# A change to a kernel

A Trainium2 kernel in raw Bass. Each change is traced through the code before it is run; then its result is given, and at the end why.

## The inputs

From the reference program:

~~~python
D_MODEL = 1024
BATCH = 1
SEQ = 512
DEPTH = 1
DEC_BATCH = 1
DEC_SEQ = 32
PAST_LEN = 256
CHUNK = 64
Q_BLOCK = 128
HG_HEADS = 4
HG_KDIM = 128
HG_VDIM = 128
HG_WIDTH = HG_HEADS * HG_KDIM
FOX_HEADS = 8
FOX_HEAD_DIM = 64
FOX_WIDTH = FOX_HEADS * FOX_HEAD_DIM
MIX_WIDTH = HG_WIDTH + FOX_WIDTH
IN_SPLITS = [HG_WIDTH, 2 * HG_WIDTH, 3 * HG_WIDTH, 4 * HG_WIDTH,
             4 * HG_WIDTH + FOX_WIDTH, 4 * HG_WIDTH + 2 * FOX_WIDTH, 4 * HG_WIDTH + 3 * FOX_WIDTH]
IN_COLS = 4 * HG_WIDTH + 3 * FOX_WIDTH + FOX_HEADS
N_EXPERTS = 16
N_GROUPS = 4
EXPERTS_PER_GROUP = N_EXPERTS // N_GROUPS
TOP_K = 2
D_EXPERT = 512
N_MOD = 6
FOX_F_BIAS_INIT = 3.0
EPS = 1e-6
kernel_name = 'hybrid_hgrn2_fox_moe_stream_step'
_drawn_inputs = setup_inputs
def setup_inputs(seed: int = 0) -> dict:
    key = jax.random.key(seed)
    ks = jax.random.split(key, 24)
    f32 = jnp.float32
    def nrm(k, shape, scale=1.0):
        return jax.random.normal(k, shape, f32) * scale
    d_in = D_MODEL ** -0.5
    return {
        'x_prompt': nrm(ks[0], (BATCH, SEQ, D_MODEL)),
        'x_sample': nrm(ks[1], (DEC_BATCH, DEC_SEQ, D_MODEL)),
        'cache_fox_k': nrm(ks[2], (DEPTH, DEC_BATCH, PAST_LEN, FOX_HEADS, FOX_HEAD_DIM)),
        'cache_fox_v': nrm(ks[3], (DEPTH, DEC_BATCH, PAST_LEN, FOX_HEADS, FOX_HEAD_DIM)),
        'cache_fox_logf': jax.nn.log_sigmoid(FOX_F_BIAS_INIT + nrm(ks[4], (DEPTH, DEC_BATCH, PAST_LEN, FOX_HEADS))),
        'state_hgrn': nrm(ks[5], (DEPTH, DEC_BATCH, HG_HEADS, HG_KDIM, HG_VDIM), 0.5),
        'c_prompt': nrm(ks[6], (BATCH, D_MODEL)),
        'c_sample': nrm(ks[7], (DEC_BATCH, D_MODEL)),
        'norm_mix_gain': 1.0 + nrm(ks[8], (DEPTH, D_MODEL), 0.02),
        'norm_ffn_gain': 1.0 + nrm(ks[9], (DEPTH, D_MODEL), 0.02),
        'w_ada': nrm(ks[10], (DEPTH, D_MODEL, N_MOD * D_MODEL), 0.5 * d_in),
        'b_ada': nrm(ks[11], (DEPTH, N_MOD * D_MODEL), 0.02),
        'w_in': nrm(ks[12], (DEPTH, D_MODEL, IN_COLS), d_in),
        'hg_lower_bounds': nrm(ks[13], (DEPTH, HG_WIDTH), 0.1),
        'hg_norm_gain': 1.0 + nrm(ks[14], (DEPTH, HG_WIDTH), 0.02),
        'fox_f_bias': FOX_F_BIAS_INIT + nrm(ks[15], (DEPTH, FOX_HEADS), 0.1),
        'fox_out_gain': 1.0 + nrm(ks[16], (DEPTH, FOX_WIDTH), 0.02),
        'w_out': nrm(ks[17], (DEPTH, MIX_WIDTH, D_MODEL), MIX_WIDTH ** -0.5),
        'w_router': nrm(ks[18], (D_MODEL, N_EXPERTS), d_in),
        'b_router': nrm(ks[19], (N_EXPERTS,), 0.01),
        'w_exp_gate': nrm(ks[20], (DEPTH, N_EXPERTS, D_MODEL, D_EXPERT), d_in),
        'w_exp_up': nrm(ks[21], (DEPTH, N_EXPERTS, D_MODEL, D_EXPERT), d_in),
        'w_exp_down': nrm(ks[22], (DEPTH, N_EXPERTS, D_EXPERT, D_MODEL), D_EXPERT ** -0.5),
        'final_norm_gain': 1.0 + nrm(ks[23], (D_MODEL,), 0.02),
    }
def setup_inputs(seed=0):
    import zlib
    import numpy as np
    out = dict(_drawn_inputs(seed))
    spreads = {}
    factors = {'state_hgrn': 8.0,
     'hg_norm_gain': 28.959,
     'fox_out_gain': 16.862,
     'final_norm_gain': 8.467,
     'norm_ffn_gain': 4.035}
    for name, (base, spread) in spreads.items():
        noise = np.random.default_rng([zlib.crc32(name.encode()), seed]).standard_normal(out[name].shape)
        drawn = base * np.exp(spread * noise) if base else spread * noise
        out[name] = jnp.asarray(drawn.astype(out[name].dtype))
    for name, factor in factors.items():
        out[name] = (out[name] * factor).astype(out[name].dtype)
    return out
~~~

## The kernel

This version passes the check below. Parts that the changes do not touch are left out, as marked.

~~~python
from contextlib import ExitStack
import concourse.bass as bass
from concourse import mybir
F32 = mybir.dt.float32
I32 = mybir.dt.int32
ALU = mybir.AluOpType
ACT = mybir.ActivationFunctionType
AX = mybir.AxisListType
P = 128
D = 1024
KT = D // P
SEQ, NDEC, PAST = 512, 32, 256
TOK = SEQ + NDEC
HALF = TOK // 2
NTILE = 5
ROWS = [P] * 4 + [NDEC]
HGH, HW = 4, 512
FH, FD = 8, 64
# ... lines 19 to 21 left out
ET = 64
CAPT = (TOK + ET - 1) // ET
MAXT = NE + 2 * TOK // ET
EPS = 1e-6
SLOT = 2048
# ... lines 27 to 30 left out
def levels(n):
    return [i for i, half in enumerate(LEVELS) if 2 * half <= n]
def bcast(ap, parts):
    return ap.partition_broadcast(parts)
def build(nc, a, out):
    ctx = ExitStack()
    with ctx:
        def sb(name, shape, dt=F32):
            return ctx.enter_context(nc.sbuf_tensor(name, shape, dt))
        def sem(name):
            return ctx.enter_context(nc.semaphore(name))
        W = sb("weights", [P, 12 * SLOT])
        x = sb("x", [P, NTILE, D])
        hT = sb("hT", [P, KT, TOK])
        R = sb("R", [P, 18560])
        ident = sb("ident", [P, P])
        cpad = sb("cpad", [P, KT, 32])
        st = sb("stats", [P, 160])
        bank = [ctx.enter_context(nc.psum_tensor(f"bank{i}", [P, 512], F32)) for i in range(8)]
        def view(t, off, *shape):
            n = 1
            for s in shape:
                n *= s
            v = t[:, off:off + n]
            if len(shape) == 2:
                v = v.rearrange("p (a b) -> p a b", b=shape[1])
            if len(shape) == 3:
                v = v.rearrange("p (a b c) -> p a b c", b=shape[1], c=shape[2])
            return v
        hflat = hT[:, :, :].rearrange("p k t -> p (k t)")
        WA = 8 * SLOT
# ... lines 62 to 66 left out
        v_fox = view(R, 11648, NTILE, HW)
        fqT = view(R, 14208, 4, TOK)
        fkT = view(R, 16384, 4, TOK)
        foxo = v_hg
# ... lines 71 to 78 left out
        kET = view(W, WA + 5120, HGH, P)
        att6 = view(W, WA + 6144, 2, 6, 32)
        attd = view(W, WA + 6528, HGH, 32)
        S = view(W, WA + 6656, HGH, P)
        hgain = view(W, WA + 7168, HW)
        lmask = view(W, WA + 7680, 6, 32)
        ip, it, ix = (view(W, WA + 6144 + 32 * n, 32).bitcast(I32) for n in range(3))
        mgt, mxf, mtmp = (view(W, WA + 6240 + 32 * n, 32) for n in range(3))
        h1 = [view(W, WA, D), view(W, WA + D, D)]
        fr = view(W, WA, TOK)
        ex = view(W, WA + 544, TOK)
        lg = view(W, WA + 1088, TOK)
        fkt = [view(W, WA + 1632, HW), view(W, WA + 2144, HW)]
        cf = view(W, WA + 3584, 800)
        msb = view(W, WA + 4608, HW)
        badd = view(W, WA + 5120, HW)
        ssel = view(W, WA + 2656, 800)
        lfo = view(W, WA + 3456, NTILE, FH)
        lpast = view(W, WA + 3496, 2, FH)
        fbias = view(W, WA + 3512, 1)
        crow = view(R, 5120, P)
        modT = view(R, 5248, 2, 2 * KT)
        gainT = view(R, 5280, KT)
        ckB = view(W, WA, FH, SEQ)
        ckS = view(W, 4 * SLOT, FH, PAST + NDEC)
        fgain = view(W, 4 * SLOT + 2304, HW)
        kc = view(hflat, 0, 2, HW)
# ... lines 106 to 116 stand in the diff
        wrt = view(R, 5776, KT, NE)
        gt = [view(W, WA + 3072, 512), view(W, WA + 3584, 512)]
        h2 = [view(R, 6528 + n * D, D) for n in range(NTILE)]
        h2T = [view(W, WA + 6144, KT, P), view(W, WA + 7168, KT, P)]
        def dram(name, shape, dt=F32):
            return nc.dram_tensor(name, shape, dt, kind="Internal").ap()
        mod_d = dram("mod_d", (2, 6 * D))
        ck_d = dram("ck_d", (FH, SEQ))
        cks_d = dram("cks_d", (FH, PAST + NDEC))
        h2_d = dram("h2_d", (TOK, D))
        y_d = dram("y_d", (2 * TOK, D))
        plan, where = [], {}
        def grp(name, b, eng):
            where[name] = len(plan)
            plan.append((name, b, eng))
# ... lines 132 to 148 left out
        for i in range(NTILE):
            grp(f"fk{i}", 4 + i % 2, "act")
            if i:
                grp(f"fkT{i - 1}", 6, "dve")
# ... lines 153 to 157 left out
        schedule = [("fv", i) for i in range(NTILE)] + [("fq", h, c) for h in range(4) for c in range(2)]
        for step, after in reversed(list(zip(range(-1, NTILE), (1, 4, 6, 8, 10, 11)))):
            schedule.insert(after + 1, ("hgrn", step))
        schedule.insert(1, ("lfT",))
        for item in schedule:
# ... lines 163 to 166 left out
            elif item[0] == "fq":
                grp(f"fq{item[1]}{item[2]}", 6 + (item[2] + 1) % 2, "act")
            else:
                i = item[1]
                if i + 1 < NTILE:
                    if i + 1 < 4:
                        grp(f"L{i + 1}", 0, "dve")
                    grp(f"Da{i + 1}", 1, "dve")
                    grp(f"Db{i + 1}", 2, "dve")
                if i >= 0:
                    grp(f"kT{i}", 3, "act")
# ... lines 178 to 195 stand in the diff
            grp(f"m{i}1", (1, 3)[i % 2], "dve")
        for i in range(NTILE):
            for c in range(2 if i < 4 else 1):
                grp(f"y{i}{c}", 4 + (2 * i + c) % 4, "dve")
# ... lines 200 to 210 left out
        rank, before, last = {}, {}, {}
        count = {"act": 0, "dve": 0}
        for name, b, eng in plan:
            count[eng] += 1
            rank[name] = (eng, count[eng])
            before[name] = last.get(b)
            last[b] = name
        def filled(eng, name):
            eng.wait_ge(pe_done, where[name] + 1)
        def taken(eng, name):
            who, n = rank[name]
            eng.wait_ge(read_out[who], n)
        order = {"act": [], "dve": []}
        def read(eng, name, ins):
            assert rank[name] == (eng, len(order[eng]) + 1), name
            order[eng].append(name)
            ins.then_inc(read_out[eng], 1)
# ... lines 228 to 253 left out
        s_cache = sem("caches_in")
# ... lines 255 to 257 left out
        s_ke = sem("end_exponents")
        s_le = sem("level_exps")
        s_zero = sem("attention_zeroed")
        s_xm = sem("level_operands_ready")
# ... lines 262 to 268 stand in the diff
        s_fo = sem("fox_out_ready")
        s_mod1 = sem("mod12_in")
        s_x2 = sem("x2_half_ready")
        s_x2q = sem("x2_squares_summed")
# ... lines 273 to 287 left out
        def vlink(dve, ins):
            steps["dve"] += 1
            ins.then_inc(s_dv, 1)
            dve.wait_ge(s_dv, steps["dve"])
        def alink(act, ins):
            steps["act"] += 1
            ins.then_inc(s_ac, 1)
            act.wait_ge(s_ac, steps["act"])
        def plink(pool, ins):
            steps["pool"] += 1
            ins.then_inc(s_pl, 1)
            pool.wait_ge(s_pl, steps["pool"])
        def both(eng, pair):
            eng.wait_ge(pair[0], 48)
            eng.wait_ge(pair[1], 32)
# ... lines 303 to 410 left out
        def load_piece(sp, par, place, e, piece, two_before):
# ... lines 412 to 414 left out
            src = (wg, wu, wd)[piece // 2][:, bass.ds(e, 1), :, :].rearrange("p o k f -> p (o k) f")
            ks = dst.shape[1] // 2
            ks = slice((piece % 2) * ks, (piece % 2 + 1) * ks)
            sp.dma_start(dst[:, ks, :], src[:, ks, :]).then_inc(s_we[par][place % 2], 16)
        def load_x(sp):
            for i in range(4):
                sp.dma_start(x[:, i, :], a["x_prompt"][0, i * P:(i + 1) * P, :]).then_inc(s_x[i], 16)
            sp.dma_start(x[0:NDEC, 4, :], a["x_sample"][0]).then_inc(s_x[4], 16)
        @block.sync
        def _(sp):
# ... lines 425 to 429 left out
            for name, _, _ in ring:
# ... lines 431 to 444 left out
                else:
                    sp.dma_start(wslot(name, HW), w_in[:, :, cols[name]:cols[name] + HW]).then_inc(s_w[s], 16)
# ... lines 447 to 470 left out
            def next_expert(par, e, uses):
                done = sp.value_load(base_i[0:1, bass.ds(e - 2, 1)], min_val=1, max_val=MAXT)
                for piece in range(6):
# ... lines 474 to 479 left out
                    if piece < 2:
                        before = (s_we[par - 1][piece], uses * 48 + 48 if par else uses * 48)
                    else:
                        before = (s_we[par][piece % 2], uses * 48 + 16 * (piece // 2))
# ... lines 484 to 491 left out
            def load_y(i):
                n = ROWS[i]
                sp.dma_start(ya[i][0:n, :], y_d[i * P:i * P + n, :]).then_inc(s_ya[i], 16)
                sp.dma_start(yb[i][0:n, :], y_d[TOK + i * P:TOK + i * P + n, :]).then_inc(s_ya[i], 16)
# ... lines 496 to 508 left out
        def _(pool):
# ... lines 510 to 532 left out
            pool.dma_start(wff, w_in[:, :, FF:FF + FH]).then_inc(s_small, 16)
# ... lines 534 to 537 left out
            for h in range(HGH):
                taken(pool, f"hq{h}1")
                g.tensor_scalar(qs[:, h, :], qs[:, h, :], float(P) ** -0.5, None, ALU.mult).then_inc(s_qs, 1)
# ... lines 541 to 570 left out
            pool.dma_start(out["fox_logf_sample"][0, 0], lfo[0:NDEC, 4, :]).then_inc(s_lout, 16)
            pool.dma_start(ck_d, cf[0:8, 0:SEQ]).then_inc(s_ckw, 16)
            pool.dma_start(cks_d, cf[0:8, SEQ:SEQ + PAST + NDEC]).then_inc(s_ckw, 16)
# ... lines 574 to 578 left out
            pool.dma_start(ckB.rearrange("p h t -> p (h t)"), bcast(ck_d.rearrange("h t -> (h t)"), P)).then_inc(s_ckr, 16)
            for i in range(3):
                taken(pool, f"fv{i}")
                pool.dma_start(vout[i * P:(i + 1) * P, :] if i < 4 else vous, v_fox[0:ROWS[i], i, :]).then_inc(s_vout, 16)
            filled(pool, "Db1")
            exponents(3)
            for i in range(3, NTILE):
                taken(pool, f"fv{i}")
                pool.dma_start(vout[i * P:(i + 1) * P, :] if i < 4 else vous, v_fox[0:ROWS[i], i, :]).then_inc(s_vout, 16)
            filled(pool, "fv4")
            pool.dma_start(ckS[0:NDEC].rearrange("p h t -> p (h t)"),
                           bcast(cks_d.rearrange("h t -> (h t)"), NDEC)).then_inc(s_ckr, 16)
            pool.dma_start(fgain, bcast(a["fox_out_gain"][0], P)).then_inc(s_ckr, 16)
            filled(pool, "Db2")
            exponents(4)
            def mask_future(q):
                blk = ckB[:, :, q * P:(q + 1) * P] if q < 4 else ckS[0:NDEC, :, PAST:]
                g.affine_select(blk, blk, [[0, FH], [-1, ROWS[q]]], ALU.is_ge, NEG, base=0,
# ... lines 597 to 617 stand in the diff
            for gi in range(2):
                n = P if gi == 0 else NDEC
                pool.dma_start(mod1[0:n, gi, :], bcast(mod_d[gi, SLOT:2 * SLOT], n)).then_inc(s_mod1, 16)
                pool.dma_start(mod2[0:n, gi, :], bcast(mod_d[gi, 4 * D:5 * D], n)).then_inc(s_mod1, 16)
            pool.dma_start(ngain, bcast(a["norm_ffn_gain"][0], P)).then_inc(s_mod1, 16)
# ... lines 623 to 629 stand in the diff
            plink(pool, g.memset(tri, 1.0))
            g.affine_select(tri, tri, [[1, P]], ALU.is_gt, 0.0, base=0, channel_multiplier=-1)
            g.memset(msk6[:, NTILE, :], 0.0)
            plink(pool, g.memset(before4, 1.0))
            g.affine_select(before4, before4, [[1, EPG], [-1, EPG]], ALU.is_gt, 0.0, base=0, channel_multiplier=0)
            g.iota(iota_r, [[1, ET]], base=0, channel_multiplier=0, allow_small_or_imprecise_dtypes=True)
            g.iota(iota_t, [[1, MAXT + 2]], base=0, channel_multiplier=0, allow_small_or_imprecise_dtypes=True)
            for c in range(2):
                g.iota(entry[:, c * NTILE:(c + 1) * NTILE, 0], [[P, NTILE]], base=0, channel_multiplier=1,
                       allow_small_or_imprecise_dtypes=True)
                ins = g.iota(entry[:, c * NTILE:(c + 1) * NTILE, 1], [[P, NTILE]], base=(c - 8) * TOK, channel_multiplier=1,
                             allow_small_or_imprecise_dtypes=True)
            ins.then_inc(s_rc, 1)
            def residual(i):
                n = ROWS[i]
                pool.wait_ge(s_x[i], 32)
                for c in range(2):
                    taken(pool, f"y{i}{c if i < 4 else 0}")
                    xs = x[0:n, i, c * 512:(c + 1) * 512]
                    g.tensor_tensor(xs, xs, gt[c][0:n, :], ALU.add).then_inc(s_x2, 1)
            def shift_h2(i):
                n, gi = ROWS[i], i // 4
                pool.wait_ge(s_h2a, i + 1)
                g.tensor_tensor(h2[i][0:n, :], h2[i][0:n, :], mod1[0:n, gi, D:2 * D], ALU.add).then_inc(s_h2, 1)
# ... lines 654 to 661 left out
            pool.dma_start(h2_d[SEQ:TOK, :], h2[4][0:NDEC, :]).then_inc(s_h2w[0], 16)
# ... lines 663 to 696 left out
            for i in range(NTILE):
                n = ROWS[i]
                pool.wait_ge(s_gated, i + 1)
                g.tensor_tensor(x[0:n, i, :], x[0:n, i, :], ya[i][0:n, :], ALU.add).then_inc(s_comb, 1)
        @block.scalar
        def _(act):
            A = nc.scalar
# ... lines 704 to 709 left out
            for i in range(NTILE):
# ... lines 711 to 714 left out
                A.activation(h1[0][0:n, :], x[0:n, i, :], ACT.Square, accum_out=st[0:n, i:i + 1]).then_inc(s_ss, 1)
# ... lines 716 to 723 left out
            for k in range(4):
                for gi, ts in ((0, slice(0, SEQ)), (1, slice(SEQ, TOK))):
                    ins = A.activation(hT[:, k, ts], hT[:, k, ts], ACT.Identity, bias=modT[:, gi, k:k + 1],
                                       scale=modT[:, gi, KT + k:KT + k + 1])
# ... lines 728 to 742 left out
            for h in range(HGH):
# ... lines 744 to 746 left out
                A.activation(ex, ex, ACT.Ln, bias=1.0).then_inc(s_ln, 1)
                act.wait_ge(s_kx, h + 1)
                A.activation(kk[:, h, :], fr, ACT.Exp).then_inc(s_kk, 1)
# ... lines 750 to 763 left out
            def exp_levels(i):
                n = ROWS[i]
                for lv in levels(n):
                    seen["lv"] += 1
                    act.wait_ge(s_lv, seen["lv"])
                    A.activation(X[i % 2][:, lv, :, 0:n], X[i % 2][:, lv, :, 0:n], ACT.Exp).then_inc(s_le, 1)
            def exp_ends(i):
                n = ROWS[i]
                act.wait_ge(s_ke, i + 1)
                A.activation(E[i % 2][:, :, 0:n], bb[:, :, i * P:i * P + n], ACT.Exp).then_inc(s_le, 1)
                A.activation(kE[i % 2][:, :, 0:n], kE[i % 2][:, :, 0:n], ACT.Exp).then_inc(s_le, 1)
            taken(act, "ff1")
            alink(act, A.activation(ssel[0:8, 0:TOK], cf[0:8, 0:TOK], ACT.Abs))
            alink(act, A.activation(ssel[0:8, 0:TOK], ssel[0:8, 0:TOK], ACT.Exp, scale=-1.0))
            A.activation(ssel[0:8, 0:TOK], ssel[0:8, 0:TOK], ACT.Ln, bias=1.0).then_inc(s_ln, 1)
# ... lines 779 to 781 left out
            for item in schedule:
                if item[0] == "fq":
                    h, c = item[1:]
                    filled(act, f"fq{h}{c}")
                    read("act", f"fq{h}{c}", A.copy(fqT[:, h, c * HALF:(c + 1) * HALF],
                                                    bank[6 + (c + 1) % 2][:, 0:HALF]))
                if item[0] == "hgrn":
                    i = item[1]
                    if i >= 0:
# ... lines 791 to 794 left out
                        read("act", f"kT{i}", A.copy(kET[0:n], bank[3][0:n, :].rearrange("p (h k) -> p h k", h=HGH)))
# ... lines 796 to 798 left out
                        for h in range(HGH):
                            A.activation(squares[0:n, h, :], bank[4][0:n, h * P:(h + 1) * P],
                                         ACT.Square, accum_out=st[0:n, 10 + 4 * i + h:11 + 4 * i + h]).then_inc(s_sq, 1)
                    if i + 2 < NTILE:
                        exp_ends(i + 2)
# ... lines 804 to 846 stand in the diff
                n = ROWS[i]
                act.wait_ge(s_x2, 2 * i + 2)
                A.activation(h2[i][0:n, :], x[0:n, i, :], ACT.Square, accum_out=st[0:n, 90 + i:91 + i]).then_inc(s_x2q, 1)
            def h2_turned(i):
# ... lines 851 to 853 left out
                for c in range(2):
                    filled(act, f"r{i}{c}")
                    read("act", f"r{i}{c}", A.copy(h2T[i % 2][:, 4 * c:4 * c + 4, 0:n],
# ... lines 857 to 864 left out
            A.activation(prb, prb, ACT.Exp).then_inc(s_lex, 1)
            def xt_low():
                A.copy(XT[:, 0:4, :], bank[0][:, 0:4 * ET].rearrange("p (k t) -> p k t", k=4)).then_inc(s_xta, 1)
# ... lines 868 to 872 left out
            def silu(t, c):
                act.wait_ge(s_gu, t * 2 + (c + 1))
                A.activation(hs[ET:2 * ET, c * 256:(c + 1) * 256], bank[2 + c][0:ET, 0:256], ACT.Silu).then_inc(s_sil, 1)
            def y_low(t):
                act.wait_ge(s_yd, t)
                act.wait_ge(s_yst, t * 16)
                A.copy(ysb[0:ET, 0:512], bank[6][0:ET, :]).then_inc(s_yea, 1)
# ... lines 880 to 890 left out
            def gate_a(i):
                n = ROWS[i]
                act.wait_ge(s_ya[i], 32)
                A.activation(ya[i][0:n, :], ya[i][0:n, :], ACT.Copy, scale=gA[0:n, i:i + 1]).then_inc(s_ga, 1)
# ... lines 895 to 897 left out
            for i in range(NTILE):
# ... lines 899 to 904 left out
                A.activation(jk[0:n, :], x[0:n, i, :], ACT.Square, accum_out=st[0:n, 100 + i:101 + i]).then_inc(s_fsq, 1)
        def route(dve, V):
# ... lines 907 to 971 left out
            tb = bank[5][0:ET, 0:2 * (MAXT + 2)].rearrange("p (t c) -> p t c", c=2)
# ... lines 973 to 988 left out
        def _(dve):
# ... lines 990 to 1017 left out
            for i in range(NTILE):
# ... lines 1019 to 1021 left out
                V.tensor_scalar(h1[i % 2][0:n, :], x[0:n, i, :], st[0:n, 5 + i:6 + i], None, ALU.mult).then_inc(s_h1, 1)
# ... lines 1023 to 1084 left out
            def operands(i):
                n, t0 = ROWS[i], i * P
                for lv in levels(n):
                    H = LEVELS[lv]
                    known["le"] += 1
                    dve.wait_ge(s_le, known["le"])
# ... lines 1091 to 1095 left out
            def end_operands(i):
                n, t0 = ROWS[i], i * P
                known["le"] += 2
                dve.wait_ge(s_le, known["le"])
# ... lines 1100 to 1109 left out
            V.scalar_tensor_tensor(lf[0:8, SEQ + PAST:], cf[0:8, SEQ:TOK], 0.0, ssel[0:8, SEQ:TOK], ALU.min, ALU.subtract).then_inc(s_lf, 1)
# ... lines 1111 to 1113 left out
            V.tensor_scalar(cf[0:8, :], cf[0:8, :], -float(FD) ** 0.5, None, ALU.mult).then_inc(s_cf, 1)
# ... lines 1115 to 1122 left out
            def attention(i):
# ... lines 1124 to 1131 left out
                for c, nm in enumerate(("Da", "Db")):
                    filled(dve, f"{nm}{i}")
                    src = bank[1 + c][0:n, 0:384].rearrange("p (h l t) -> p h l t", h=2, l=6)
# ... lines 1135 to 1159 left out
            for item in schedule:
                if item[0] == "lfT":
                    filled(dve, "lfT")
                    vlink(dve, V.tensor_copy(lfo[:, 0:4, :], bank[3][:, 0:32].rearrange("p (a b) -> p a b", a=4)))
                    read("dve", "lfT", V.tensor_copy(lfo[0:NDEC, 4, :], bank[3][0:NDEC, 32:40]))
                if item[0] == "fv":
# ... lines 1166 to 1168 left out
                    if i < 4:
                        read("dve", f"fv{i}", V.tensor_copy(v_fox[:, i, :], b[:, :]))
                    else:
                        for j in range(4):
                            ins = V.tensor_copy(v_fox[0:NDEC, 4, j * P:(j + 1) * P], b[32 * j:32 * j + 32, 0:P])
                        read("dve", f"fv{i}", ins)
# ... lines 1175 to 1182 left out
                    if 0 < i + 2 < NTILE:
                        end_exponents(i + 2)
                        end_operands(i + 2)
            dve.wait_ge(s_ckr, 48)
# ... lines 1187 to 1215 stand in the diff
                n, c = ROWS[i], 85 + QT.index(i)
                V.scalar_tensor_tensor(foxo[0:n, i, :], foxo[0:n, i, :], st[0:n, c:c + 1], fgain[0:n, :], ALU.mult, ALU.mult).then_inc(s_fo, 1)
            for i in range(NTILE):
                n = ROWS[i]
                filled(dve, f"m{i}1")
                read("dve", f"m{i}1", V.tensor_copy(hT[:, 4:8, i * P:i * P + n],
                                                    bank[(1, 3)[i % 2]][:, :].rearrange("p (k t) -> p k t", k=4)[:, :, 0:n]))
            dve.wait_ge(s_mod1, 80)
            for gi in range(2):
                n = P if gi == 0 else NDEC
                sc = mod2[0:n, gi, :]
                ins = V.scalar_tensor_tensor(sc, sc, 1.0, ngain[0:n, :], ALU.add, ALU.mult)
            vlink(dve, ins)
            def scale_h2(i):
                n, gi = ROWS[i], i // 4
                dve.wait_ge(s_x2q, i + 1)
                rstd(st[0:n, 95 + i:96 + i], st[0:n, 90 + i:91 + i], D)
                V.scalar_tensor_tensor(h2[i][0:n, :], x[0:n, i, :], st[0:n, 95 + i:96 + i], mod2[0:n, gi, :],
                                       ALU.mult, ALU.mult).then_inc(s_h2a, 1)
            for i in range(4):
                for c in range(2):
# ... lines 1237 to 1239 left out
                    read("dve", f"y{i}{c}", V.tensor_tensor(gt[c], bank[4 + (2 * i + c) % 4][:, :],
# ... lines 1241 to 1251 left out
            for c in range(2):
                xs = x[0:NDEC, 4, c * 512:(c + 1) * 512]
                V.tensor_tensor(xs, xs, gt[c][0:NDEC, :], ALU.add).then_inc(s_x2, 1)
# ... lines 1255 to 1257 left out
            V.tensor_tensor(h2[4][0:NDEC, :], h2[4][0:NDEC, :], mod1[0:NDEC, 1, D:2 * D], ALU.add).then_inc(s_h2s, 1)
# ... lines 1259 to 1293 left out
            def combine(i):
# ... lines 1295 to 1297 left out
                vlink(dve, V.scalar_tensor_tensor(A_, B_, gB[0:n, i:i + 1], A_, ALU.mult, ALU.add))
                V.tensor_tensor(A_, A_, gateF[0:n, gi, :], ALU.mult).then_inc(s_gated, 1)
            def roots(first, stop):
                dve.wait_ge(s_fsq, stop)
                rstd(st[:, 105 + first:105 + stop], st[:, 100 + first:100 + stop], D)
            def normalise(i):
                n = ROWS[i]
                V.scalar_tensor_tensor(ya[i][0:n, :], x[0:n, i, :], st[0:n, 105 + i:106 + i], fing[0:n, :],
# ... lines 1306 to 1308 left out
            roots(0, 3)
            normalise(0)
            normalise(1)
            normalise(2)
# ... lines 1313 to 1331 stand in the diff
            issued = []
            def begin(name):
                if before[name]:
                    taken(pe, before[name])
            def end(name, ins):
                assert where[name] == len(issued), (name, len(issued), plan[len(issued)])
                issued.append(name)
                ins.then_inc(pe_done, 1)
            def chunk(b, k4=4):
                return b[:, :].rearrange("p (k t) -> p k t", k=k4)
            pe.wait_ge(s_ident, 1)
            pe.wait_ge(s_c, 48)
            end("cT", T.transpose(bank[0][:, 0:24], crow[0:24, :], ident[0:24, 0:24]))
            def ada(r, b, first, stop):
                if first == 0:
                    begin(f"ada{r}")
                for k in range(first, stop):
                    loaded(pe, f"ada{r}_{k}")
                    w = wslot(f"ada{r}_{k}", SLOT)[:, 0, :]
                    for j in range(4):
                        ins = T.matmul(bank[b][32 * j:32 * j + 32, :], cpad[:, k, :], w[:, j * 512:(j + 1) * 512],
                                       start=(k == 0), stop=(k == KT - 1))
                if stop == KT:
                    end(f"ada{r}", ins)
            def turned(name, b, src, n, blocks):
                begin(name)
                for j in range(blocks):
                    ins = T.transpose(chunk(bank[b])[:, j, 0:n], src[0:n, j * P:(j + 1) * P], ident[0:n, 0:n])
                end(name, ins)
# ... lines 1361 to 1426 left out
            def attention(i):
# ... lines 1428 to 1439 left out
                for c, nm in enumerate(("Da", "Db")):
                    begin(f"{nm}{i}")
                    pe.wait_ge(s_xm, level_operands(i + 1, 0))
                    src = bank[1 + c][:, 0:384].rearrange("p (h l t) -> p h l t", h=2, l=6)
                    for hh in range(2):
                        h = 2 * c + hh
                        for lv in range(2, 8):
                            for j in range(n // 32):
                                b = slice(32 * j, 32 * j + 32)
                                tb = slice(t0 + 32 * j, t0 + 32 * j + 32)
# ... lines 1450 to 1452 left out
            def output_and_state(i):
# ... lines 1454 to 1465 left out
                for h in range(HGH):
                    o = bank[4][0:n, h * P:(h + 1) * P]
                    if i:
                        T.matmul(o, qE[i % 2][:, h, 0:n], (S if i < 4 else S_sample)[:, h, :], start=True, stop=False)
                    ins = T.matmul(o, attT[i % 2][0:n, h, 0:n], v_hg[0:n, i, h * P:(h + 1) * P], start=(i == 0), stop=True)
                end(f"ho{i}", ins)
                begin(f"S{i}")
                taken(pe, f"kT{i}")
                for h in range(HGH):
                    ins = T.matmul(bank[5][:, h * P:(h + 1) * P], kET[0:n, h, :], v_hg[0:n, i, h * P:(h + 1) * P], start=True, stop=True)
                end(f"S{i}", ins)
            loaded(pe, "fv")
            for item in schedule:
                if item[0] == "lfT":
                    begin("lfT")
                    pe.wait_ge(s_lf, 1)
                    for i in range(NTILE):
                        n = ROWS[i]
                        c0 = i * P if i < 4 else SEQ + PAST
                        ins = T.transpose(bank[3][0:n, i * FH:(i + 1) * FH], lf[0:8, c0:c0 + n], ident[0:8, 0:8])
                    end("lfT", ins)
                elif item[0] == "fv":
                    token_major("fv", item[1], 6 + item[1] % 2)
                elif item[0] == "fq":
                    if item[1:] == (0, 0):
                        loaded(pe, "fq")
                    feature_block("fq", *item[1:], 6 + (item[2] + 1) % 2)
                else:
                    i = item[1]
                    if i + 1 < NTILE:
# ... lines 1496 to 1539 stand in the diff
            for i in range(NTILE):
                n = ROWS[i]
                pe.wait_ge(s_fo, i + 1)
                turned(f"m{i}1", (1, 3)[i % 2], foxo[:, i, :], n, 4)
            taken(pe, "m40")
# ... lines 1545 to 1547 left out
            def turn_h2(i):
                pe.wait_ge(*((s_h2, i + 1) if i < 4 else (s_h2s, 1)))
                for c in range(2):
                    turned(f"r{i}{c}", c, h2[i][:, c * 512:(c + 1) * 512], ROWS[i], 4)
            def router(i):
                n = ROWS[i]
                if i == 0:
                    begin("lg")
# ... lines 1556 to 1558 left out
                for k in range(KT):
                    ins = T.matmul(bank[2][0:n, i * NE:(i + 1) * NE], h2T[i % 2][:, k, 0:n], wrt[:, k, :], start=(k == 0), stop=(k == KT - 1))
                if i == NTILE - 1:
                    end("lg", ins)
# ... lines 1563 to 1673 left out
~~~

## The check

Each version is built for the chip and then run in the instruction-level simulator with its race detector on. The run must end, and the outputs must be finite and agree with the reference within bounds. A version can fail by a data race, a semaphore race, a deadlock, NaN or inf, wrong values, a read of memory that it has not written, or a refusal by the build. The simulator fills memory that was never written with NaN and refuses most reads of bytes that still belong to an earlier tile.

## Change 1, to the kernel above

~~~diff
--- before.py
+++ after.py
@@ -106,11 +106,11 @@
         vc = view(hflat, D, 2, HW)
         kcT = view(hflat, 2 * D, 4, PAST)
         lf = view(W, 6656, 800)
-        pp = [view(W, 0, 512), view(W, 512, 512)]
-        pT = [view(W, 1024, 4, P), view(W, 1536, 4, P)]
-        osq = view(W, 2048, HW)
+        pp = [view(W, 512 * n, 512) for n in range(4)]
+        pT = [view(W, 2048 + 512 * n, 4, P) for n in range(4)]
+        osq = view(R, 4352, HW)
+        oT = view(W, WA + 6144, 4, P)
         wff = view(W, WA + 7872, KT, FH)
-        fq_odd = view(R, 4352, 4, TOK)
         mod1 = view(R, 0, 2, 2 * D)
         mod2 = view(W, WA + 4096, 2, D)
         ngain = view(W, WA + 7168, D)
@@ -178,18 +178,31 @@
                     grp(f"ho{i}", 4, "dve")
                     grp(f"S{i}", 5, "dve")
         QT = [3, 2, 1, 0, 4]
-        for n, q in enumerate(QT):
-            if n == 3:
-                grp("kcT0", 6, "act")
-                grp("kcT1", 7, "act")
-            for h in range(FH + 1):
-                if h < FH:
-                    grp(f"s{q}{h}", h % 2, "dve")
-                if h == 1 and n:
-                    grp(f"fo{QT[n - 1]}", 4 + (n - 1) % 2, "dve")
-                if h:
-                    grp(f"t{q}{h - 1}", 2 + h % 2, "act")
-        grp(f"fo{QT[4]}", 4, "dve")
+        steps_of = [(n_q, q, c) for n_q, q in enumerate(QT) for c in range(4)]
+        fox = []
+        for s in range(len(steps_of) + 3):
+            if s < len(steps_of):
+                fox.append(("s", *steps_of[s]))
+            if 0 < s <= len(steps_of):
+                fox.append(("t", *steps_of[s - 1]))
+            if 1 < s <= len(steps_of) + 1:
+                fox.append(("v", *steps_of[s - 2]))
+            if s > 2 and s % 4 == 2:
+                fox.append(("o", *steps_of[s - 3]))
+        for kind, n_q, q, c in fox:
+            if kind == "s":
+                if n_q == 3 and c == 0:
+                    grp("kcT0", 7, "act")
+                    grp("kcT1", 7, "act")
+                for h in (2 * c, 2 * c + 1):
+                    grp(f"s{q}{h}", 2 * (c % 2) + h % 2, "dve")
+            if kind == "t":
+                grp(f"t{q}{2 * c}", 4, "act")
+                grp(f"t{q}{2 * c + 1}", 5, "dve")
+            if kind == "v" and c == 3:
+                grp(f"fo{q}", 6, "dve")
+            if kind == "o":
+                grp(f"ob{q}", 7, "dve")
         for i in range(NTILE):
             grp(f"m{i}0", (0, 2)[i % 2], "act")
         for i in range(NTILE):
@@ -262,7 +275,7 @@
         s_qk = sem("qE_kE_ready")
         s_att = sem("attention_ready")
         s_sq = sem("ho_squares_summed")
-        s_split = sem("queries_split")
+        s_oT = sem("fox_outT_ready")
         s_mask = sem("ck_masked")
         s_pexp = sem("fox_exp_ready")
         s_fq = sem("fox_squares_summed")
@@ -597,21 +610,13 @@
                                 channel_multiplier=1).then_inc(s_mask, 1)
             pool.wait_ge(s_ckr, 48)
             mask_future(QT[0])
-            pool.wait_ge(s_le, sum(len(levels(n)) + 2 for n in ROWS))
-            pool.wait_ge(s_mask, 1)
-            plink(pool, g.memset(fq_odd[0:64], 0.0))
-            for h in range(4):
-                taken(pool, f"fq{h}1")
-                g.tensor_copy(fq_odd[64:128, h, :], fqT[64:128, h, :]).then_inc(s_split, 1)
-                pool.wait_ge(s_split, 2 * h + 1)
-                g.memset(fqT[64:128, h, :], 0.0).then_inc(s_split, 1)
-                pool.wait_ge(s_split, 2 * h + 2)
             sp_o = out["hgrn_state_prompt"].rearrange("l b h k v -> k (l b h) v")
             ss_o = out["hgrn_state_sample"].rearrange("l b h k v -> k (l b h) v")
             taken(pool, "S3")
             pool.dma_start(sp_o, S).then_inc(s_sout, 16)
             taken(pool, "S4")
             pool.dma_start(ss_o, S_sample).then_inc(s_sout, 16)
+            taken(pool, "fq31")
             pool.dma_start(kc, a["cache_fox_k"].rearrange("l b (j p) h d -> p (l b j) (h d)", p=P)).then_inc(s_cache, 16)
             pool.dma_start(vc, a["cache_fox_v"].rearrange("l b (j p) h d -> p (l b j) (h d)", p=P)).then_inc(s_cache, 16)
             taken(pool, "ho4")
@@ -623,7 +628,7 @@
             for n, q in enumerate(QT[1:]):
                 taken(pool, f"s{QT[n]}{FH - 1}")
                 mask_future(q)
-            taken(pool, "fo4")
+            taken(pool, "ob4")
             pool.dma_start(wrt, a["w_router"].rearrange("(k p) e -> p k e", p=P)).then_inc(s_brt, 16)
             pool.dma_start(brt, bcast(a["b_router"], P)).then_inc(s_brt, 16)
             g.memset(ones, 1.0)
@@ -804,43 +809,42 @@
             def fox_squares(n_q):
                 q = QT[n_q]
                 n = ROWS[q]
-                taken(act, f"fo{q}")
+                taken(act, f"ob{q}")
                 if n_q:
                     act.wait_ge(s_fq, n_q)
                 A.activation(osq[0:n, :], foxo[0:n, q, :], ACT.Square, accum_out=st[0:n, 80 + n_q:81 + n_q]).then_inc(s_fq, 1)
-            m = 0
-            for n_q, q in enumerate(QT):
+            for kind, n_q, q, c in fox:
                 n = ROWS[q]
                 nb = q + 1 if q < 4 else 3
                 L = (q + 1) * P if q < 4 else PAST + NDEC
-                if n_q == 3:
-                    for c in range(2):
-                        filled(act, f"kcT{c}")
-                        read("act", f"kcT{c}", A.copy(kcT[:, :, c * P:(c + 1) * P], bank[6 + c][:, :].rearrange("p (a b) -> p a b", a=4)))
-                for h in range(FH + 1):
-                    if h < FH:
+                buf = 2 * (c % 2)
+                if kind == "s":
+                    if n_q == 3 and c == 0:
+                        for j in range(2):
+                            filled(act, f"kcT{j}")
+                            read("act", f"kcT{j}", A.copy(kcT[:, :, j * P:(j + 1) * P], bank[7][:, :].rearrange("p (a b) -> p a b", a=4)))
+                    for h in (2 * c, 2 * c + 1):
                         taken(act, f"s{q}{h}")
-                        A.activation(pp[h % 2][0:n, 0:L], pp[h % 2][0:n, 0:L], ACT.Exp, bias=st[0:n, 50 + h:51 + h], scale=-1.0,
-                                     accum_out=st[0:n, 60 + 8 * (n_q % 2) + h:61 + 8 * (n_q % 2) + h]).then_inc(s_pexp, 1)
-                        m += 1
-                    if h:
-                        hh = h - 1
-                        filled(act, f"t{q}{hh}")
-                        src = bank[2 + h % 2][:, :].rearrange("p (a b) -> p a b", a=4)
-                        if q < 4:
-                            ins = A.copy(pT[h % 2][:, 0:nb, :], src[:, 0:nb, :])
-                        else:
-                            alink(act, A.copy(pT[h % 2][:, 0:2, 0:NDEC], src[:, 0:2, 0:NDEC]))
-                            ins = A.copy(pT[h % 2][0:NDEC, 2, 0:NDEC], src[0:NDEC, 2, 0:NDEC])
-                        read("act", f"t{q}{hh}", ins)
-                    if n_q and h == 2:
+                        sums = 60 + 8 * (n_q % 2) + h
+                        A.activation(pp[buf + h % 2][0:n, 0:L], pp[buf + h % 2][0:n, 0:L], ACT.Exp, bias=st[0:n, 50 + h:51 + h], scale=-1.0,
+                                     accum_out=st[0:n, sums:sums + 1]).then_inc(s_pexp, 1)
+                if kind == "t":
+                    filled(act, f"t{q}{2 * c}")
+                    src = bank[4][:, :].rearrange("p (a b) -> p a b", a=4)
+                    if q < 4:
+                        ins = A.copy(pT[buf][:, 0:nb, :], src[:, 0:nb, :])
+                    else:
+                        alink(act, A.copy(pT[buf][:, 0:2, 0:NDEC], src[:, 0:2, 0:NDEC]))
+                        ins = A.copy(pT[buf][0:NDEC, 2, 0:NDEC], src[0:NDEC, 2, 0:NDEC])
+                    read("act", f"t{q}{2 * c}", ins)
+                    if n_q and c == 2:
                         fox_squares(n_q - 1)
             fox_squares(4)
             for i in range(NTILE):
                 n = ROWS[i]
                 filled(act, f"m{i}0")
                 if i == 0:
-                    filled(act, "fo4")
+                    filled(act, "ob4")
                 read("act", f"m{i}0", A.copy(hT[:, 0:4, i * P:i * P + n],
                                              bank[(0, 2)[i % 2]][:, :].rearrange("p (k t) -> p k t", k=4)[:, :, 0:n]))
             def square_x2(i):
@@ -1187,29 +1191,43 @@
             def fox_normalise(n_q):
                 q = QT[n_q]
                 n = ROWS[q]
-                filled(dve, f"fo{q}")
+                filled(dve, f"ob{q}")
                 dve.wait_ge(s_pexp, (n_q + 1) * FH)
                 ls = 60 + 8 * (n_q % 2)
                 vlink(dve, V.reciprocal(st[0:n, ls:ls + 8], st[0:n, ls:ls + 8]))
-                read("dve", f"fo{q}", V.tensor_tensor(
-                    foxo[0:n, q, :].rearrange("p (h d) -> p h d", h=FH), bank[4 + n_q % 2][0:n, :].rearrange("p (h d) -> p h d", h=FH),
+                read("dve", f"ob{q}", V.tensor_tensor(
+                    foxo[0:n, q, :].rearrange("p (h d) -> p h d", h=FH), bank[7][0:n, :].rearrange("p (h d) -> p h d", h=FH),
                     st[0:n, ls:ls + 8].unsqueeze(2).broadcast_to([n, FH, FD]), ALU.mult))
-            for n_q, q in enumerate(QT):
+            for kind, n_q, q, c in fox:
                 n = ROWS[q]
+                nb = q + 1 if q < 4 else 3
                 L = (q + 1) * P if q < 4 else PAST + NDEC
-                cb = (ckB if q < 4 else ckS)
-                dve.wait_ge(s_mask, 1 + n_q)
-                for h in range(FH):
-                    m = n_q * FH + h
-                    filled(dve, f"s{q}{h}")
-                    if m >= 2:
-                        pq, ph = (QT[(m - 2) // FH], (m - 2) % FH)
-                        filled(dve, f"t{pq}{ph}")
-                    read("dve", f"s{q}{h}", V.tensor_tensor_reduce(pp[h % 2][0:n, 0:L], bank[h % 2][0:n, 0:L], cb[0:n, h, 0:L],
-                                                                   -float(FD) ** -0.5, 3e38, ALU.add, ALU.min, st[0:n, 50 + h:51 + h]))
-                    if n_q and h == 1:
-                        fox_normalise(n_q - 1)
-            fox_normalise(4)
+                buf = 2 * (c % 2)
+                if kind == "s":
+                    cb = (ckB if q < 4 else ckS)
+                    if c == 0:
+                        dve.wait_ge(s_mask, 1 + n_q)
+                    for h in (2 * c, 2 * c + 1):
+                        filled(dve, f"s{q}{h}")
+                        earlier = 4 * n_q + c - 2
+                        if earlier >= 0:
+                            filled(dve, f"t{QT[earlier // 4]}{2 * (earlier % 4) + h % 2}")
+                        read("dve", f"s{q}{h}", V.tensor_tensor_reduce(pp[buf + h % 2][0:n, 0:L], bank[buf + h % 2][0:n, 0:L], cb[0:n, h, 0:L],
+                                                                       -float(FD) ** -0.5, 3e38, ALU.add, ALU.min, st[0:n, 50 + h:51 + h]))
+                if kind == "t":
+                    filled(dve, f"t{q}{2 * c + 1}")
+                    src = bank[5][:, :].rearrange("p (a b) -> p a b", a=4)
+                    if q < 4:
+                        ins = V.tensor_copy(pT[buf + 1][:, 0:nb, :], src[:, 0:nb, :])
+                    else:
+                        vlink(dve, V.tensor_copy(pT[buf + 1][:, 0:2, 0:NDEC], src[:, 0:2, 0:NDEC]))
+                        ins = V.tensor_copy(pT[buf + 1][0:NDEC, 2, 0:NDEC], src[0:NDEC, 2, 0:NDEC])
+                    read("dve", f"t{q}{2 * c + 1}", ins)
+                if kind == "v" and c == 3:
+                    filled(dve, f"fo{q}")
+                    read("dve", f"fo{q}", V.tensor_copy(oT[:, :, 0:n], bank[6][:, :].rearrange("p (a b) -> p a b", a=4)[:, :, 0:n]))
+                if kind == "o":
+                    fox_normalise(n_q)
             dve.wait_ge(s_fq, NTILE)
             rstd(st[:, 85:90], st[:, 80:85], HW)
             for i in range(NTILE):
@@ -1313,19 +1331,21 @@
             roots(3, NTILE)
             normalise(3)
             normalise(4)
-        def fox_values(pe, T, n_q, q, h, end=None):
-            n = ROWS[q]
-            taken(pe, f"t{q}{h}")
+        def fox_values(pe, T, n_q, q, c):
+            n, buf = ROWS[q], 2 * (c % 2)
+            taken(pe, f"t{q}{2 * c}")
+            taken(pe, f"t{q}{2 * c + 1}")
             widths = [P] * (q + 1) if q < 4 else [P, P, NDEC]
-            hc = slice(h * FD, (h + 1) * FD)
             for j, w in enumerate(widths):
-                if q < 4:
-                    v = v_fox[:, j, hc]
-                else:
-                    v = vc[:, j, hc] if j < 2 else v_fox[0:NDEC, 4, hc]
-                ins = T.matmul(bank[4 + n_q % 2][0:n, hc], pT[(h + 1) % 2][0:w, j, 0:n], v, start=(j == 0), stop=(j == len(widths) - 1))
-            if end:
-                end(f"fo{q}", ins)
+                for h in (2 * c, 2 * c + 1):
+                    hc = slice(h * FD, (h + 1) * FD)
+                    if q < 4:
+                        v = v_fox[:, j, hc]
+                    else:
+                        v = vc[:, j, hc] if j < 2 else v_fox[0:NDEC, 4, hc]
+                    ins = T.matmul(bank[6][FD * (h % 2):FD * (h % 2) + FD, c * P:c * P + n], v, pT[buf + h % 2][0:w, j, 0:n],
+                                   start=(j == 0), stop=(j == len(widths) - 1))
+            return ins
         @block.tensor
         def _(pe):
             T = nc.tensor
@@ -1496,44 +1516,52 @@
                         attention(i + 1)
                     if i >= 0:
                         output_and_state(i)
-            m = 0
-            for n_q, q in enumerate(QT):
+            for kind, n_q, q, c in fox:
                 n = ROWS[q]
                 qc = slice(q * P, q * P + n)
-                if n_q == 3:
-                    pe.wait_ge(s_cache, 32)
-                    for c in range(2):
-                        turned(f"kcT{c}", 6 + c, kc[:, c, :], P, 4)
-                for h in range(FH + 1):
-                    if h < FH:
+                buf = 2 * (c % 2)
+                widths = [P] * (q + 1) if q < 4 else [P, P, NDEC]
+                pair = (2 * c, 2 * c + 1)
+                if kind == "s":
+                    if n_q == 3 and c == 0:
+                        pe.wait_ge(s_cache, 32)
+                        for j in range(2):
+                            turned(f"kcT{j}", 7, kc[:, j, :], P, 4)
+                    if n_q == 0:
+                        taken(pe, f"fq{c}1")
+                    if q == 4:
+                        taken(pe, "kcT1")
+                    for h in pair:
                         begin(f"s{q}{h}")
-                        if n_q == 0:
-                            pe.wait_ge(s_split, 2 * (h // 2) + 2)
-                        lhs = (fq_odd if h % 2 else fqT)[:, h // 2, qc]
+                    for h in pair:
+                        hr = slice(FD * (h % 2), FD * (h % 2) + FD)
+                        lhs, b = fqT[hr, c, qc], bank[buf + h % 2]
                         if q < 4:
-                            ins = T.matmul(bank[h % 2][0:n, 0:(q + 1) * P], lhs, fkT[:, h // 2, 0:(q + 1) * P], start=True, stop=True)
+                            ins = T.matmul(b[0:n, 0:(q + 1) * P], lhs, fkT[hr, c, 0:(q + 1) * P], start=True, stop=True)
                         else:
-                            taken(pe, "kcT1")
-                            T.matmul(bank[h % 2][0:n, 0:PAST], lhs, kcT[:, h // 2, :], start=True, stop=True)
-                            ins = T.matmul(bank[h % 2][0:n, PAST:PAST + n], lhs, fkT[:, h // 2, qc], start=True, stop=True)
+                            T.matmul(b[0:n, 0:PAST], lhs, kcT[hr, c, :], start=True, stop=True)
+                            ins = T.matmul(b[0:n, PAST:PAST + n], lhs, fkT[hr, c, qc], start=True, stop=True)
                         end(f"s{q}{h}", ins)
-                    if h == 1 and n_q:
-                        fox_values(pe, T, n_q - 1, QT[n_q - 1], FH - 1, end)
-                    if h:
-                        hh = h - 1
-                        begin(f"t{q}{hh}")
-                        m += 1
-                        pe.wait_ge(s_pexp, m)
-                        tb = chunk(bank[2 + h % 2])
-                        widths = [P] * (q + 1) if q < 4 else [P, P, NDEC]
+                if kind == "t":
+                    for h in pair:
+                        begin(f"t{q}{h}")
+                        pe.wait_ge(s_pexp, 8 * n_q + h + 1)
+                        tb = chunk(bank[4 + h % 2])
                         for j, w in enumerate(widths):
-                            ins = T.transpose(tb[0:w, j, 0:n], pp[hh % 2][0:n, j * P:j * P + w], ident[0:n, 0:n])
-                        end(f"t{q}{hh}", ins)
-                        if hh == 1:
-                            begin(f"fo{q}")
-                        if hh:
-                            fox_values(pe, T, n_q, q, hh - 1)
-            fox_values(pe, T, 4, QT[4], FH - 1, end)
+                            ins = T.transpose(tb[0:w, j, 0:n], pp[buf + h % 2][0:n, j * P:j * P + w], ident[0:n, 0:n])
+                        end(f"t{q}{h}", ins)
+                if kind == "v":
+                    if c == 0 and before[f"fo{q}"]:
+                        taken(pe, before[f"fo{q}"])
+                    ins = fox_values(pe, T, n_q, q, c)
+                    if c == 3:
+                        end(f"fo{q}", ins)
+                if kind == "o":
+                    begin(f"ob{q}")
+                    taken(pe, f"fo{q}")
+                    for j in range(4):
+                        ins = T.transpose(chunk(bank[7])[0:n, j, :], oT[:, j, 0:n], ident[:, :])
+                    end(f"ob{q}", ins)
             for i in range(NTILE):
                 n = ROWS[i]
                 turned(f"m{i}0", (0, 2)[i % 2], G[:, i, :], n, 4)
~~~

### Trace

1. Hunks in order.
   - Views: `pp` becomes four 512-float buffers at W 0..2047. `pT` becomes four at W 2048..4095. `osq` moves to R 4352..4863. `oT` is new at W WA+6144..6655. `fq_odd` goes.
   - Plan: the `fox` list. Scores use banks 0-3, `t` uses 4 (act) and 5 (dve), `fo` uses 6, new `ob` uses 7, `kcT0/1` use 7.
   - Semaphores: `s_split` goes; `s_oT` is unused.
   - Pool: the split block goes, `taken(pool, "fq31")` comes, and `fo4` becomes `ob4`.
   - Act, DVE and PE loops are rewritten. `fox_values` now produces a transposed output.

2. Does the list end properly? `steps_of` has 20 entries and s runs 0..22. At s=0: s0. At s=1: s1, t0. At s=2: s2, t1, v0, with `o` blocked by `s > 2`. At s=5: s5, t4, v3 (fo3). At s=6: s6, t5, v4, and o on step 3. At s=21: v19. At s=22: o19. All five `ob` groups appear.

3. Do plan order and issue order agree? For one `s` item the plan has kcT0, kcT1 (n_q=3, c=0), then two scores; PE ends the same names in that order. `t` gives even then odd. `fo` is appended at c=3 and ended there. Act reads kcT0, kcT1, then even `t`. DVE reads the two scores, odd `t`, fo, ob. Both asserts hold.

4. Is a PSUM bank reused too soon? Bank 0 at step 2 follows step 0, and `begin` waits for its DVE read. Bank 6: v4 at c=0 waits `before[fo2]`, which is fo3, read at DVE step 5. Bank 7: ob2 is planned at s=10, kcT0 at s=12, ob1 at s=14. Each goes through `begin`, and kcT1 waits for act's kcT0 read. No engine pair shares a bank without a wait.

5. Are the score operands legal and right? Head h uses rows 64*(h%2)..+64 of block c for both `fqT` and `fkT`, so each operand pair starts at 0 or at 64. The old form zeroed the other half of the query and contracted 128 rows, which gives the same product. Even heads write bank `buf`, odd heads `buf+1`. The Trainium skill on TensorE and PSUM warns that different row tiles must not write one bank together; here row tile 0 always uses banks 0 or 2, and row tile 64 uses 1 or 3. Handover to other uses goes through `begin`.

6. Do interleaved accumulations in bank 6 clear each other? At j=0 head 0 starts on partitions 0..63 and head 1 on 64..127, then j=1 adds to both. The Trainium skill's PSUM page states that a starting matmul clears bits over the bank times the quadrants it writes, and groups in different quadrants are independent. Head 1's start touches quadrants 2 and 3 only. The start at c=1 clears bits of c=0's columns, but that group is complete and its data stays. Different column tiles may write one bank together.

7. Is the shape right? `v` is [w, 64] and `pT` is [w, n], so the output is [64, n] at columns c*128..c*128+n. Partition 64*(h%2)+d of chunk c is feature h*64+d. `T.transpose(chunk(bank[7])[0:n, j, :], oT[:, j, 0:n], ident)` puts it at column j*128+64*(h%2)+d, which is h*64+d. For q=4, n=32, each chunk writes and reads 32 columns on all 128 partitions.

8. Can `pp` be overwritten early? At step k DVE waits for `t` of step k-2 with the same parity: k=2, h=4 gives earlier=0 and `t30`; k=19, h=7 gives earlier=17 and `t43`. The transpose waits `s_pexp` of 8*n_q+h+1, matching act's running count, so exp is finished too. The scalar `st[50+h]` is rewritten four steps later, behind the same waits.

9. Can `pT` be overwritten early? Step k's copy waits for `t` of step k, issued at s=k+1, while values of k-2 were issued at s=k. PE matmuls complete in program order, so that read is finished. Values wait for both the act and DVE copies.

10. `oT` covers exactly att6 (6144..6527) and attd (6528..6655), stopping before S at 6656. `filled fo3` comes after all HGRN matmuls, and so after the DVE attention work whose results those matmuls use; any act or pool reader there would sit in left-out lines. The next oT write is at s=9 behind `fo2`, which follows ob3 on PE. PE reads after `taken(pe, fo{q})`.

11. What left with the split block? It held waits for `s_le` and every fq read. PE now has `taken(pe, f"fq{c}1")` for c=0..3. The cache load into hT, which fq31 still reads, now has `taken(pool, "fq31")`. `fkT` was written by DVE before the reads that `begin("s30")` counts. mod1's DMA still follows S4, fq31 and ho4.

12. `osq` in R: the first write follows `taken(act, "ob3")`, after all HGRN work on PE and DVE. mod1 ends at 4095, crow starts at 5120 and wrt at 5776. The positions of `ones`, `tri` and similar, which pool writes after ob4 while act may square, are left out. W slots 0-1: the old buffers already touched both, and S-level PE order ends earlier weight reads; later load waits are left out.

13. Is there a cycle? At s=12 act waits kcT0; PE needs ob2's read from DVE s=10, and nothing there needs act s=12. Squares at s=4n_q+3 need ob from s=4n_q+2. DVE's s(k) needs t(k-2) from PE s=k-1. Every edge goes back or follows item order.

14. Normalise: sums of n_q are read at s=4n_q+6 and rewritten by exps at 4n_q+8 behind a later DVE read. Act's m copies into hT wait for ob4, so kcT and vc are dead.

15. No fault follows from printed lines. The riskiest new access is the interleaved pair in bank 6, closed by `FD * (h % 2)` giving disjoint quadrants. The residual doubt is osq against unseen views. The forecast is a pass.

Verdict before the run: it passes the check (chance of passing: 84 in 100).

### Result

The version passed the check. It also gave the right result on a Trainium2 chip.

## Why change 1 passed

A near version failed with a data race:

~~~text
RaceCondition: Single-core race (core 0)
WRITE(hT) without proper synchronization with prior op READ(hT) which is PE instruction #1157, but this WRITE is only synchronized with PE instructions through #1156. The current op is SDMA packets on SWDGE queue 0 (qPoolDynamic) engines 0,1,2,3,4,5,6,7,8,9,10,11,12,13,14,15 (#34 on engine 0).
Prior Instruction I-3937 :  PE Matmult wait:S[act_read_out]>=38 out=[dt.float32@bank6_set:[[512, 128], [1, 272]]] in=[dt.float32@hT_set+272:[[4352, 128], [1, 272]], dt.float32@weights_set+12672:[[24576, 128], [1, 128]]] start_tensor_calc=True stop_tensor_calc=False tile_size=(128, 128) tile_position=(0, 0) 
[cut]
~~~

From that version to this one:

~~~diff
--- before.py
+++ after.py
@@ -617,4 +617,5 @@
             taken(pool, "S4")
             pool.dma_start(ss_o, S_sample).then_inc(s_sout, 16)
+            taken(pool, "fq31")
             pool.dma_start(kc, a["cache_fox_k"].rearrange("l b (j p) h d -> p (l b j) (h d)", p=P)).then_inc(s_cache, 16)
             pool.dma_start(vc, a["cache_fox_v"].rearrange("l b (j p) h d -> p (l b j) (h d)", p=P)).then_inc(s_cache, 16)
~~~

The change removes Pool's query split, and with it `taken(pool, f"fq{h}1")` for h = 0..3. Those waits also held back the cache DMAs that overwrite hT: `kc` and `vc` are views at hT floats 0..1023 and 1024..2047.

`taken(pool, "S4")` does not replace them. The insertion list puts `("hgrn", 4)` after base index 11, which is `fq30`, so PE issues S4 and only then `fq31`, which still reads hT. The line that keeps the order is `taken(pool, "fq31")`, ahead of both DMAs. It waits for act's copy out of the bank, and act copies only after `filled(act, "fq31")`, so the PE reads are complete.

The near version lacks exactly that line. Its message has a Pool-queue DMA writing hT against PE #1157, synchronized only through #1156. The operands identify the matmul. `hT_set+272` is the second half (HALF = 272). The output is bank 6, which `6 + (1 + 1) % 2` gives. The weight offset 12672 = 6·2048 + 3·128 gives head 3. This is fq31's k = 0 matmul, the first after S4. The message names the pair, and the code supplies the rule: a wait on S4 covers nothing issued after it. The passing kernel before the change was protected by the fourth split wait.

The trace in hindsight. The forecast was right. Step 11 decided it: it listed the waits lost with the split block and closed the hT load with `taken(pool, "fq31")`. It did not show that S4 precedes fq31 in `schedule`, which is why the S4 wait is insufficient. Step 15 called the interleaved pair in bank 6 the riskiest access; the near run exposed the hT load, and step 6's quadrant argument holds. Steps 10 and 12 left other users of `oT`, `osq` and weight slots 0-1 to left-out lines. The pass settles those doubts for the checker; on the chip only a right result is reported.

To carry over. When a removed block contains waits, list every later DMA on that queue that relied on them, and check in the issue order whether the remaining wait names the group of the last reader of the overwritten buffer, or one issued after it.
